# A change to a kernel

A Trainium2 kernel in Tile. Each change is traced through the code before it is run; then its result is given, and at the end why.

## The inputs

From the reference program:

~~~python
D_MODEL = 1024
BATCH = 1
SEQ = 512
DEPTH = 2
N_MIXERS = 4
EPS = 1e-6
D_FF = 2816
REL_BUCKETS = 32
REL_MAX_DIST = 2048
REL_HEADS = 8
A_HEADS = 8
A_HEAD_DIM = D_MODEL // A_HEADS
IDX_HEADS = 8
IDX_DIM = 64
TOPK_MAX = 256
Q_BLOCK = 128
A_SPLITS = (D_MODEL, 2 * D_MODEL, 3 * D_MODEL,
            3 * D_MODEL + IDX_HEADS * IDX_DIM,
            3 * D_MODEL + IDX_HEADS * IDX_DIM + IDX_DIM)
A_IN = 3 * D_MODEL + IDX_HEADS * IDX_DIM + IDX_DIM + IDX_HEADS
B_CHUNK = 128
B_HALF = 3 * D_MODEL
B_GROUPS = 8
C_KERNEL = 31
D_PAIRS = ((128, 1), (512, 4), (2048, 16))
D_NGROUPS = len(D_PAIRS)
D_HEADS = 8
D_HEAD_DIM = 64
D_BLOCK = 128
D_SPAN = D_BLOCK * max(dil for _, dil in D_PAIRS)
D_IN = 3 * D_NGROUPS * D_HEADS * D_HEAD_DIM
D_OUT = D_HEADS * D_HEAD_DIM
kernel_name = "hybrid_interleaved_dsa_gmlp_conv_dilated"
_drawn_inputs = setup_inputs
def setup_inputs(seed: int = 0) -> dict:
    key = jax.random.key(seed)
    ks = jax.random.split(key, 32)
    nrm = lambda k, shape, s: jax.random.normal(k, shape, jnp.float32) * s
    nA, nB, nC, nD = n_uses(0), n_uses(1), n_uses(2), n_uses(3)
    D = D_MODEL
    return {
        "x": nrm(ks[0], (BATCH, SEQ, D), 1.0),
        "norm_g": 1.0 + nrm(ks[1], (DEPTH, 3, D), 0.05),
        "final_g": 1.0 + nrm(ks[2], (D,), 0.05),
        "ffn_w_in": nrm(ks[3], (DEPTH, 2, D, 2 * D_FF), D ** -0.5),
        "ffn_w_out": nrm(ks[4], (DEPTH, 2, D_FF, D), D_FF ** -0.5),
        "rel_table": nrm(ks[5], (REL_BUCKETS, REL_HEADS), 0.5),
        "a_w_in": nrm(ks[6], (nA, D, A_IN), D ** -0.5),
        "a_w_out": nrm(ks[7], (nA, D, D), D ** -0.5),
        "b_w_in": nrm(ks[8], (nB, D, 2 * B_HALF), D ** -0.5),
        "b_b_in": nrm(ks[9], (nB, 2 * B_HALF), 0.02),
        "b_ln_g": 1.0 + nrm(ks[10], (nB, B_HALF), 0.05),
        "b_ln_b": nrm(ks[11], (nB, B_HALF), 0.02),
        "b_w_sp": nrm(ks[12], (nB, B_GROUPS, B_CHUNK, B_CHUNK), B_CHUNK ** -0.5),
        "b_b_sp": 1.0 + nrm(ks[13], (nB, B_GROUPS, B_CHUNK), 0.05),
        "b_w_out": nrm(ks[14], (nB, B_HALF, D), B_HALF ** -0.5),
        "c_w_pw1": nrm(ks[15], (nC, D, 2 * D), D ** -0.5),
        "c_b_pw1": nrm(ks[16], (nC, 2 * D), 0.02),
        "c_w_dw": nrm(ks[17], (nC, C_KERNEL, D), C_KERNEL ** -0.5),
        "c_b_dw": nrm(ks[18], (nC, D), 0.02),
        "c_ln_g": 1.0 + nrm(ks[19], (nC, D), 0.05),
        "c_ln_b": nrm(ks[20], (nC, D), 0.02),
        "c_w_pw2": nrm(ks[21], (nC, D, D), D ** -0.5),
        "c_b_pw2": nrm(ks[22], (nC, D), 0.02),
        "d_w_in": nrm(ks[23], (nD, D, D_IN), D ** -0.5),
        "d_w_out": nrm(ks[24], (nD, D_OUT, D), D_OUT ** -0.5),
    }
def setup_inputs(seed=0):
    import zlib
    import numpy as np
    out = dict(_drawn_inputs(seed))
    spreads = {}
    factors = {'b_b_in': 3.843, 'b_ln_g': 3.371, 'b_ln_b': 8.0, 'b_b_sp': 3.186}
    for name, (base, spread) in spreads.items():
        noise = np.random.default_rng([zlib.crc32(name.encode()), seed]).standard_normal(out[name].shape)
        drawn = base * np.exp(spread * noise) if base else spread * noise
        out[name] = __import__('jax').numpy.asarray(drawn.astype(out[name].dtype))
    for name, factor in factors.items():
        out[name] = (out[name] * factor).astype(out[name].dtype)
    return out
~~~

## The kernel

This version passes the check below. Parts that the changes do not touch are left out, as marked.

~~~python
import itertools
import math
from contextlib import ExitStack
import numpy as np
import concourse.bass as bass
import concourse.tile as tile
from concourse import mybir
from concourse.masks import make_identity
from concourse._compat import with_exitstack
F32 = mybir.dt.float32
F32R = mybir.dt.float32r
I32 = mybir.dt.int32
AF = mybir.ActivationFunctionType
ALU = mybir.AluOpType
PSUM = bass.MemoryType.PSUM
P = 128
D = 1024
S = 512
KD = D // P
NT = S // P
DFF = 2816
EPS = 1e-6
HEADS = 8
IDX_HEADS = 8
IDX_DIM = 64
TOPK = 128
BUCKETS = 32
MAX_DIST = 2048
BH = 3072
NBH = BH // P
GROUPS = 8
GT = NBH // GROUPS
MAGIC = float(0x5F3759DF)
NOT_CAUSAL = -3.0e38
TAKEN = -3.3e38
MASKED = -3.0e38
LOAD = 8
HALF = S // 2
CHUNKS = (3, 4, 3)
FFN_PLAN = "PPPP" + "SSS" + "P" * 8 + "SSSS" + "P" * 8 + "SSS" + "P" * 6
PLAN = FFN_PLAN + "P" * 37 + FFN_PLAN + FFN_PLAN + "P" * 72 + FFN_PLAN + "P" * 6
N_LOADS = sum(4 if k == "S" else 1 for k in PLAN)
N_PIECES = N_LOADS * LOAD
TBW = 640
class WeightStream:
    RINGS = {"raw": 4, "r22": 1, "w": 3, "x": 2}
    FORMS = 7
    def __init__(self, nc, pool, dram):
        self.nc, self.pool, self.dram = nc, pool, dram
        self.spool = None
        self.specs = []
        self.loads, self.units = [], []
        for kind in PLAN:
            base, n = len(self.units), len(self.loads)
            if kind == "P":
                self.loads.append(("raw", base))
                self.units.append(("P", n, 0))
            else:
                self.loads += [("raw", base + 4), ("raw", base + 4), ("r22", base + 6), ("raw", base + 5)]
                self.units += [("F", n, f) for f in range(self.FORMS)]
        self.used = {r: [] for r in self.RINGS}
        self.raw, self.conv = {}, {}
        self.sum = None
        self.loaded = self.converted = 0
        self.current, self.at = -1, LOAD
        self.half_done = False
        self.background = []
        self.pops = 1
        self.lo_engine = nc.vector
    def _free(self, ring, below):
        used, n = self.used[ring], self.RINGS[ring]
        return len(used) < n or used[-n] < below
    def _load_to(self, n, between=None):
        while self.loaded < min(n, N_LOADS):
            i = self.loaded
            ring, last = self.loads[i]
            if not self._free(ring, self.converted) or (ring == "r22" and self.spool is None):
                return
            if ring == "r22":
                t = self.spool.tile([P, LOAD * P], F32, tag="r22", bufs=1, name=f"raw{i}")
            else:
                t = self.pool.tile([P, LOAD * P], F32, tag="raw", bufs=4, name=f"raw{i}")
            self.used[ring].append(last)
            if between is None:
                self.nc.sync.dma_start(t, self.dram[i])
            else:
                half = LOAD // 2 * P
                self.nc.sync.dma_start(t[:, :half], self.dram[i, :, :half])
                between()
                self.nc.sync.dma_start(t[:, half:], self.dram[i, :, half:])
            self.raw[i] = t
            self.loaded += 1
    def _parts(self, u, ring):
        pool = self.pool if ring == "w" else self.spool
        hi = pool.tile([P, LOAD * P], F32R, tag=ring + "hi", bufs=self.RINGS[ring], name=f"whi{u}")
        lo = pool.tile([P, LOAD * P], F32R, tag=ring + "lo", bufs=self.RINGS[ring], name=f"wlo{u}")
        self.used[ring].append(u)
        self.conv[u] = (hi, lo)
        return hi, lo
    def _split(self, src, hi, lo, s=slice(0, LOAD * P)):
        self.nc.scalar.activation(hi[:, s], src[:, s], AF.Copy)
        self.lo_engine.tensor_tensor(lo[:, s], src[:, s], hi[:, s].bitcast(F32), op=ALU.subtract)
    def start(self, between):
        self._load_to(1, between)
    def first_half(self):
        hi, lo = self._parts(0, "w")
        self._split(self.raw[0], hi, lo, slice(0, LOAD // 2 * P))
        self.converted = 1
    def _source(self, i, f):
        r11, r21, r22, r12 = (self.raw.get(i + j) for j in range(4))
        tt = self.nc.vector.tensor_tensor
        if f == 0:
            return r11
        if f == 1:
            self.sum = self.spool.tile([P, LOAD * P], F32, tag="wsum", bufs=1, name=f"wsum{i}")
            tt(self.sum, r21, r22, op=ALU.add)
            return self.sum
        if f == 2:
            tt(self.sum, self.sum, r11, op=ALU.subtract)
            return self.sum
        if f == 3:
            return r12
        if f == 4:
            tt(r21, r11, r21, op=ALU.subtract)
            return r21
        if f == 5:
            tt(r12, r12, self.sum, op=ALU.subtract)
            return r12
        return r22
    def _convert_to(self, n):
        while self.converted < min(n, len(self.units)):
            u = self.converted
            kind, i, f = self.units[u]
            if kind == "F" and self.spool is None:
                break
            self._load_to(self.loaded + 4)
            rings = [r for r in ("w", "x")[:1 if kind == "P" else 2] if self._free(r, self.current)]
            if not rings:
                break
            src = self.raw[i] if kind == "P" else self._source(i, f)
            hi, lo = self._parts(u, rings[0])
            if kind == "P" and u < 3:
                for h in range(2):
                    self._split(src, hi, lo, slice(h * LOAD // 2 * P, (h + 1) * LOAD // 2 * P))
            else:
                self._split(src, hi, lo)
            self.conv.pop(u - 8, None)
            self.raw.pop(i - 8, None)
            self.converted += 1
            self._load_to(self.loaded + 4)
            if kind == "P":
                for _ in range(min(2 * self.pops, len(self.background))):
                    self.background.pop(0)()
    def _next(self):
        self.current += 1
        u = self.current
        if u:
            self._convert_to(u + 1 + min(4, u + 1))
        assert self.converted > u
        return u
    def take(self, *specs):
        if self.at == LOAD:
            u, self.at = self._next(), 0
            assert self.units[u][0] == "P"
        if self.current == 0 and self.at == LOAD // 2:
            self._split(self.raw[0], *self.conv[0], slice(LOAD // 2 * P, LOAD * P))
            self._convert_to(2)
        s = slice(self.at * P, (self.at + len(specs)) * P)
        self.at += len(specs)
        assert self.at <= LOAD
        self.specs += specs
        hi, lo = self.conv[self.current]
        return hi[:, s], lo[:, s]
    def form(self, f, specs):
        assert self.at == LOAD
        u = self._next()
        assert self.units[u][0] == "F" and self.units[u][2] == f
        if f == 0:
            self.specs += specs
        return self.conv[u]
    def background_until(self, done):
        while not done():
            self.background.pop(0)()
@with_exitstack
def tile_trunk(ctx: ExitStack, tc, specs_out, xT, wst, gT, rel, onehot, bu, bv, lng, lnb, wspT, bsp, out):
    nc = tc.nc
    const = ctx.enter_context(tc.tile_pool(name="const", bufs=1))
    wpool = ctx.enter_context(tc.tile_pool(name="wpool", bufs=1))
    small = ctx.enter_context(tc.tile_pool(name="small", bufs=1))
    psum = ctx.enter_context(tc.tile_pool(name="psum", bufs=1, space=PSUM))
    dram = ctx.enter_context(tc.tile_pool(name="dram", bufs=1, space=bass.MemoryType.DRAM))
    ctx.enter_context(tc.manual_schedule())
    counter = [0]
    def uname(s):
        counter[0] += 1
        return f"{s}_{counter[0]}"
    def pad(pool, size):
        pool.tile([P, size // 4], F32, name=uname("pad"))
    W = WeightStream(nc, wpool, wst)
    mm = nc.tensor.matmul
    def bank(tag="acc"):
        return psum.tile([P, 512], F32, tag=tag, bufs=4, name=uname(tag))
    H = [const.tile([P, S], F32, name=f"h{j}") for j in range(KD)]
    pad(const, 480)
    XH = [const.tile([P, S], F32R, name=f"xh{j}") for j in range(KD)]
    XL = [const.tile([P, S], F32R, name=f"xl{j}") for j in range(KD)]
    pad(const, 32)
    pad(small, 32)
    g_sb = const.tile([P, 7, KD], F32, name="g_sb")
# ... lines 210 to 215 left out
    ident = const.tile([P, P], F32, name="ident")
    make_identity(nc, ident)
    ones = const.tile([P, P], F32, name="ones")
    nc.vector.memset(ones, 1.0)
    ones_r = const.tile([P, P], F32R, name="ones_r")
    nc.scalar.activation(ones_r, ones, AF.Copy)
    def rsqrt(v, shape):
        i = small.tile(shape, I32, tag=f"s0_{shape[1]}", bufs=1, name=uname("nwi"))
        t = small.tile(shape, F32, tag=f"s1_{shape[1]}", bufs=1, name=uname("nwt"))
        y = small.tile(shape, F32, tag=f"nwy{shape[1]}", bufs=1, name=uname("nwy"))
        nc.vector.tensor_scalar(i, v.bitcast(I32), 1, None, op0=ALU.logical_shift_right)
        nc.vector.tensor_scalar(y.bitcast(I32), i, -1.0, MAGIC, op0=ALU.mult, op1=ALU.add)
        for _ in range(3):
            nc.vector.tensor_tensor(t, y, y, op=ALU.mult)
            nc.vector.scalar_tensor_tensor(t, t, -0.5, v, op0=ALU.mult, op1=ALU.mult)
            nc.vector.scalar_tensor_tensor(y, t, 1.5, y, op0=ALU.add, op1=ALU.mult)
        return y
    acc = [None]
    def weigh(j, norm):
        g = g_sb[:, norm, j:j + 1]
        nc.scalar.activation(XH[j], H[j], AF.Copy, scale=g)
        nc.vector.scalar_tensor_tensor(XL[j], H[j], g, XH[j].bitcast(F32), op0=ALU.mult, op1=ALU.subtract)
    def square(j, s=slice(0, S), adder=nc.vector):
        if j == 0:
            if s.start == 0:
                acc[0] = small.tile([P, S], F32, tag="acc", bufs=1, name=uname("sqacc"))
            nc.scalar.activation(acc[0][:, s], H[j][:, s], AF.Square)
        else:
            sq = small.tile([P, S], F32, tag="s0_512", bufs=1, name=uname("sq"))
            nc.scalar.activation(sq[:, s], H[j][:, s], AF.Square)
            adder.tensor_tensor(acc[0][:, s], acc[0][:, s], sq[:, s], op=ALU.add)
    def prepare(j, norm):
        weigh(j, norm)
        square(j)
    def token_scale(tag="aux"):
        ah = small.tile([P, S], F32R, tag="s0_512", bufs=1, name=uname("ah"))
        al = small.tile([P, S], F32R, tag="s1_512", bufs=1, name=uname("al"))
        nc.scalar.activation(ah, acc[0], AF.Copy)
        nc.vector.tensor_tensor(al, acc[0], ah.bitcast(F32), op=ALU.subtract)
        ps = bank(tag)
        mm(ps, ones_r, ah, start=True, stop=False)
        mm(ps, ones_r, al, start=False, stop=True)
        v = small.tile([P, S], F32, tag="ms", bufs=1, name=uname("ms"))
        nc.vector.tensor_scalar(v, ps, 1.0 / D, EPS, op0=ALU.mult, op1=ALU.add)
        return rsqrt(v, [P, S])
    def as_columns(rb):
        ps = bank("aux")
        for t in range(NT):
            nc.tensor.transpose(ps[:, t * P:(t + 1) * P], rb[:, t * P:(t + 1) * P], ident)
        c = small.tile([P, NT], F32, tag="rcol", bufs=1, name=uname("rcol"))
        nc.vector.tensor_copy(c, ps.rearrange("p (t q) -> p t q", q=P)[:, :, 0])
        return c
    def mul3(ps, w, x, first, last, **kw):
        (wh, wl), (xh, xl) = w, x
        mm(ps, wh, xh, start=first, stop=False, **kw)
        mm(ps, wh, xl, start=False, stop=False, **kw)
        mm(ps, wl, xh, start=False, stop=last, **kw)
    def x_parts(k):
        return XH[k], XL[k]
    def group(banks, cols, K, spec, parts=x_parts, hooks={}, stop=True):
        for k in range(K):
            for ps, c in zip(banks, cols):
                mul3(ps, W.take(spec(k, c)), parts(k), k == 0, stop and k == K - 1)
            if k in hooks:
                hooks[k]()
        if K in hooks:
            hooks[K]()
    def single(ps, c, K, spec, parts=x_parts):
        for k in range(K):
            mul3(ps, W.take(spec(k, c)), parts(k), k == 0, k == K - 1)
    def split(src, hi, lo):
        nc.scalar.activation(hi, src, AF.Copy)
        nc.vector.tensor_tensor(lo, src, hi.bitcast(F32), op=ALU.subtract)
    def scale_columns(ps):
        for t in range(NT):
            mm(ps[:, t:t + 1], acc[0][:, t * P:(t + 1) * P], ones[:, :1], start=True, stop=True)
        v = small.tile([P, NT], F32, tag="vcol", bufs=1, name=uname("vcol"))
        nc.vector.tensor_scalar(v, ps[:, :NT], 1.0 / D, EPS, op0=ALU.mult, op1=ALU.add)
        return rsqrt(v, [P, NT])
    def scale_rows(rc, ps):
        for t in range(NT):
            mm(ps[:, t * P:(t + 1) * P], rc[:, t:t + 1].broadcast_to([P, P]), ident, start=True, stop=True)
        rb = small.tile([P, S], F32, tag="nwy512", bufs=1, name=uname("rb"))
        rh = small.tile([P, S], F32, tag="ms", bufs=1, name=uname("rh"))
        nc.scalar.activation(rb, ps, AF.Copy)
        nc.scalar.activation(rh, ps, AF.Copy, scale=0.5)
        return rb, rh
    def ffn(layer, which, norm, finish, begin=None, hooks=None, parts=1):
        NJ = DFF // P
        KP = KD // 2
        n1, n2 = slice(0, HALF), slice(HALF, S)
        with tc.tile_pool(name=uname("ffn"), bufs=1) as fp:
            W.spool = fp
            pad(fp, 352 if begin else 448)
            TH = [fp.tile([P, 4, HALF], F32R, name=uname("th")) for _ in range(KP)]
            TL = [fp.tile([P, 4, HALF], F32R, name=uname("tl")) for _ in range(KP)]
            def gate_tile():
                return fp.tile([P, 2, S], F32, tag="gate", bufs=2, name=uname("gate"))
            def y_tiles():
                return (fp.tile([P, 2, S], F32R, tag="yh", bufs=4, name=uname("yh")),
                        fp.tile([P, 2, S], F32R, tag="yl", bufs=4, name=uname("yl")))
# ... lines 317 to 320 left out
            def sums(kp):
                xg, t = gate_tile(), gate_tile()
                for i in range(2):
                    k = 2 * kp + i
                    nc.scalar.activation(xg[:, i], H[k], AF.Copy, scale=g_sb[:, norm, k:k + 1])
                tt = nc.gpsimd.tensor_tensor
                tt(t[:, 0, n1], xg[:, 0, n2], xg[:, 0, n1], op=ALU.subtract)
                tt(t[:, 0, n2], xg[:, 1, n2], xg[:, 0, n2], op=ALU.subtract)
                tt(t[:, 1, n1], xg[:, 1, n2], t[:, 0, n1], op=ALU.subtract)
                tt(t[:, 1, n2], xg[:, 1, n1], t[:, 1, n1], op=ALU.subtract)
                split(t.rearrange("p a b -> p (a b)"), TH[kp].rearrange("p a b -> p (a b)"),
                      TL[kp].rearrange("p a b -> p (a b)"))
            def right(f, kp):
                if f in (0, 3, 5):
                    k, s = ((2 * kp, n1), (2 * kp + 1, n1), (2 * kp + 1, n2))[(0, 3, 5).index(f)]
                    return XH[k][:, s], XL[k][:, s]
                i = {1: 0, 4: 1, 2: 2, 6: 3}[f]
                return TH[kp][:, i], TL[kp][:, i]
            def spec_in(k, c):
                return ("ffn_w_in", (layer, which), k * P, [(0, c * P, P)])
            def spec_pairs(pair):
                return [spec_in(2 * kp + odd, col + pair + p)
                        for odd, col in ((0, 0), (0, NJ), (1, NJ), (1, 0)) for p in range(2) for kp in range(KP)]
            R, Y, later = {}, [], []
            def as_y(g):
                yh, yl = y_tiles()
                flat = "p a b -> p (a b)"
                nc.scalar.activation(yh.rearrange(flat), g.rearrange(flat), AF.Copy)
                later.append(lambda: nc.vector.tensor_tensor(yl.rearrange(flat), g.rearrange(flat),
                                                             yh.rearrange(flat).bitcast(F32), op=ALU.subtract))
                Y.append((yh, yl))
            def step():
                for _ in range(min(1, len(later))):
                    later.pop(0)()
            def flush():
                while later:
                    later.pop(0)()
            def plain_pairs(banks, g):
                for i in range(2):
                    nc.vector.tensor_tensor(g[:, i], banks[2 * i], R["b"], op=ALU.mult)
                nc.scalar.activation(g, g, AF.Silu)
                def up():
                    for i in range(2):
                        nc.vector.tensor_tensor(g[:, i], g[:, i], banks[2 * i + 1], op=ALU.mult)
                later.append(up)
                later.append(lambda: as_y(g))
            def two_pairs(pair, tag, between=()):
                A, B, C = bank(tag), bank(tag), bank(tag)
                g = gate_tile()
                specs = spec_pairs(pair)
                copies = {}
                def product(f, ps, first, last):
                    wh, wl = W.form(f, specs)
                    for p in range(2):
                        for kp in range(KP):
                            s = slice((p * KP + kp) * P, (p * KP + kp + 1) * P)
                            mul3(ps[:, p * HALF:(p + 1) * HALF], (wh[:, s], wl[:, s]), right(f, kp),
                                 first and kp == 0 and p == 0, last and kp == KP - 1, skip_group_check=True)
                def copy(name, ps):
                    copies[name] = fp.tile([P, S], F32, tag=name, bufs=1, name=uname(name))
                    nc.scalar.activation(copies[name], ps, AF.Copy)
                def halves(x):
                    return x.rearrange("p (q n) -> p q n", n=HALF)
                between = list(between)
                def tick():
                    if between:
                        between.pop(0)()
                    step()
                product(0, A, True, True)
                copy("m1", A)
                tick()
                product(1, C, True, True)
                copy("m5", C)
                tick()
                product(2, A, False, True)
                copy("u2", A)
                tick()
                product(3, B, True, True)
                nc.vector.tensor_tensor(g[:, :, n1], halves(B), halves(copies["m1"]), op=ALU.add)
                tick()
                product(4, A, False, True)
                copy("u3", A)
                nc.gpsimd.tensor_tensor(copies["u3"], copies["u3"], copies["m5"], op=ALU.add)
                tick()
                product(5, C, False, True)
                nc.vector.tensor_tensor(g[:, :, n2], halves(C), halves(copies["u2"]), op=ALU.add)
                nc.gpsimd.tensor_tensor(g, g, R["b"].unsqueeze(1).broadcast_to([P, 2, S]), op=ALU.mult)
                tick()
                product(6, A, False, True)
                flush()
                def up():
                    nc.vector.tensor_tensor(g[:, :, n1], g[:, :, n1], halves(A), op=ALU.mult)
                    nc.vector.tensor_tensor(g[:, :, n2], g[:, :, n2], halves(copies["u3"]), op=ALU.mult)
                later.append(lambda: nc.scalar.activation(g, g, AF.Silu))
                later.append(up)
                later.append(lambda: as_y(g))
            def scale():
                R["ps"] = R.get("ps") or bank("aux")
                R["c"] = scale_columns(R["ps"])
            def spread():
                R["b"], R["h"] = scale_rows(R["c"], R["ps"])
            banks = [bank() for _ in range(4)]
            group(banks, [0, NJ, 1, NJ + 1], KD, spec_in,
                  hooks={k: lambda k=k: (hooks[k]() if hooks else None, k == 3 and not hooks and scale(),
                                         k == 5 and not hooks and spread(), k % 2 and sums(k // 2))
                         for k in range(KD)})
            g0 = gate_tile()
            if hooks:
                R["ps"] = bank("aux")
            done, n_dp = 0, 0
            for ci, dps in enumerate(CHUNKS):
                p0, Y[:] = done, []
                done += 2 * dps
                if ci == 0:
                    done += 2
                for i in range(dps):
                    pair = 2 + 2 * n_dp
                    between = ()
                    if n_dp == 0:
                        between = [scale, spread, lambda: plain_pairs(banks, g0)]
                        between = between if hooks else between[2:]
                    two_pairs(pair, "acc" if n_dp % 2 else "aux", between)
# ... lines 443 to 445 left out
                tag0 = "acc" if n_dp % 2 else "aux"
                tag1 = "aux" if n_dp % 2 else "acc"
                def spec_out(k, c, p0=p0):
                    return ("ffn_w_out", (layer, which), (p0 + k) * P, [(0, c * P, P)])
                end = ci == len(CHUNKS) - 1
# ... lines 451 to 453 left out
                for at in range(0, S, n):
                    s = slice(at, at + n)
                    def y_parts(k):
                        return Y[k // 2][0][:, k % 2, s], Y[k // 2][1][:, k % 2, s]
                    def add(j, ps):
                        t = gate_tile()[:, 0]
                        nc.vector.tensor_tensor(t[:, s], ps[:, s], R["h"][:, s], op=ALU.mult)
                        nc.vector.tensor_tensor(H[j][:, s], H[j][:, s], t[:, s], op=ALU.add)
                        if end:
                            finish(j, s)
# ... lines 464 to 471 left out
    def load_table(oh_sb):
        rel_sb = bp.tile([BUCKETS, HEADS], F32, name="rel_sb")
        nc.gpsimd.dma_start(rel_sb, rel)
        nc.gpsimd.dma_start(oh_sb, onehot)
        return rel_sb, oh_sb
    def bias_rows(rel_sb, oh_sb, oh):
        rows = bp.tile([HEADS, TBW], F32, name="rows")
        rh = bp.tile([BUCKETS, HEADS], F32R, name="rh")
        rl = bp.tile([BUCKETS, HEADS], F32R, name="rl")
        nc.scalar.activation(oh, oh_sb, AF.Copy)
        split(rel_sb, rh, rl)
        for s in (slice(0, TBW // 2), slice(TBW // 2, TBW)):
            ps = bank("aux")
            mm(ps[:HEADS, :TBW // 2], rh, oh[:, s], start=True, stop=False)
            mm(ps[:HEADS, :TBW // 2], rl, oh[:, s], start=False, stop=True)
            nc.vector.tensor_copy(rows[:, s], ps[:HEADS, :TBW // 2])
        d = dram.tile([HEADS, P, TBW], F32, name="dist")
        nc.gpsimd.dma_start(d, rows.unsqueeze(1).broadcast_to([HEADS, P, TBW]))
        return d
    def mixer_a(dist, next_norm):
# ... lines 492 to 494 left out
        def spec_a(k, c):
            if c == "kw":
                return ("a_w_in", (0,), k * P, [(0, KI0, IDX_DIM), (IDX_DIM, WI0, IDX_HEADS)])
            return ("a_w_in", (0,), k * P, [(0, c, P)])
        with ExitStack() as stack:
            ap = stack.enter_context(tc.tile_pool(name="mixa", bufs=1))
            V = [ap.tile([P, D], F32, name=f"v{t}") for t in range(NT)]
            score = {b: ap.tile([P, (b + 1) * P], F32, name=f"score{b}") for b in range(1, NT)}
            pad(ap, 352)
            rq = ap.tile([P, NT], F32, name="rq")
            caus = ap.tile([P, P], F32, name="caus")
# ... lines 506 to 509 left out
            R = {}
            def scale():
                R["b"] = token_scale("acc")
            kw = bank()
# ... lines 514 to 516 left out
            QK = {}
            def projections(heads, tag):
                for h in heads:
                    for which in range(2):
# ... lines 521 to 524 left out
                        t = ap.tile([P, S], F32, tag="qk", bufs=12, name=uname("qk"))
# ... lines 526 to 530 left out
            def max8(b, m):
                m[0] = ap.tile([P, 8], F32, tag="m8", bufs=4, name=uname("m8"))
                nc.vector.max(m[0], score[b])
            def replace8(b, m):
                nc.vector.match_replace(out=score[b], in_to_replace=m[0], in_values=score[b], imm_value=TAKEN)
            def to_mask(b):
                nc.vector.tensor_scalar(score[b], score[b], (TAKEN + NOT_CAUSAL) / 2, MASKED,
                                        op0=ALU.is_gt, op1=ALU.mult)
                mask[b] = score[b]
            def top_k(b):
                m = [None]
                return [lambda: max8(b, m), lambda: replace8(b, m)] * (TOPK // 8) + [lambda: to_mask(b)]
            def interleave(a, b):
                pairs = [f for ab in zip(a, b) for f in ab]
                n = min(len(a), len(b))
                return pairs + a[n:] + b[n:]
            with tc.tile_pool(name="mixai", bufs=1) as ip:
                ki = ip.tile([P, S], F32, name="ki")
                kh = ip.tile([P, S], F32R, name="kh")
                kl = ip.tile([P, S], F32R, name="kl")
                wiT = ip.tile([IDX_DIM + IDX_HEADS, S], F32, name="wiT")
                wi = ip.tile([P, NT, IDX_HEADS], F32, name="wi")
# ... lines 553 to 560 left out
                for h in range(IDX_HEADS):
                    a, b = (lo, hi) if h % 2 == 0 else (hi, lo)
                    t = ip.tile([P, S], F32R, name=f"qs{h}")
# ... lines 564 to 581 left out
                def score_one(b, h):
# ... lines 583 to 588 left out
                    rl = ip.tile([P, S], F32, tag="rl", bufs=3, name=uname("rl"))
# ... lines 590 to 619 left out
            vp = stack.enter_context(tc.tile_pool(name="mixav", bufs=1))
            pad(vp, 352)
            O = {}
            first = []
            def spec_o(k, c):
                return ("a_w_out", (0,), k * P, [(0, c * P, P)])
            def out_first():
                first.extend(bank() for _ in range(4))
                for k in range(HEADS - 1):
                    while k not in O:
                        yield
                    for j in range(3):
                        mul3(first[j], W.take(spec_o(k, j)), O[k], k == 0, False)
                        yield
            fill = itertools.chain(projections(range(4, HEADS), "acc"), out_first())
            def filler(n):
                for _ in range(n):
                    next(fill, None)
            prob, tb, turned = {}, {}, {}
            def load_bias(h):
                t = vp.tile([P, S], F32, tag="tb", bufs=3, name=uname("tb"))
                nc.gpsimd.dma_start(t, bass.AP(tensor=dist.tensor, offset=dist.offset + h * P * TBW + P - 1,
                                               ap=[[TBW - 1, P], [1, S]]))
                tb[h] = t
            def logits(h, b):
# ... lines 645 to 647 left out
                lg = vp.tile([P, S], F32, tag="lg", bufs=2, name=uname("lg"))
                pr = vp.tile([P, S], F32, tag="pr", bufs=5, name=uname("pr"))
                st = vp.tile([P, 4], F32, tag="st", bufs=5, name=uname("st"))
# ... lines 651 to 658 left out
            def normalize(h, b):
                n = (b + 1) * P
                pr, st = prob[h, b]
                nc.vector.reciprocal(st[:, 3:4], st[:, 2:3])
                nc.vector.tensor_scalar(pr[:, :n], pr[:, :n], st[:, 3:4], None, op0=ALU.mult)
            def turn(h, b):
                n = (b + 1) * P
                pr, _ = prob.pop((h, b))
                ps = bank("aux")
                for j in range(b + 1):
                    nc.tensor.transpose(ps[:, j * P:(j + 1) * P], pr[:, j * P:(j + 1) * P], ident)
                pT = vp.tile([P, S], F32, tag="pT", bufs=2, name=uname("pT"))
                nc.scalar.activation(pT[:, :n], ps[:, :n], AF.Copy)
                turned[h, b] = pT
            po = [None]
            def values(h, b):
                if b == 0:
                    po[0] = first[3] if first else bank()
                pT = turned.pop((h, b))
                for j in range(b + 1):
                    mm(po[0][:, b * P:(b + 1) * P], V[j][:, h * P:(h + 1) * P], pT[:, j * P:(j + 1) * P],
                       start=j == 0, stop=j == b)
                if b == NT - 1:
                    oh = vp.tile([P, S], F32R, name=f"oh{h}")
                    ol = vp.tile([P, S], F32R, name=f"ol{h}")
                    split(po[0], oh, ol)
                    O[h] = (oh, ol)
# ... lines 686 to 707 left out
            def finish(j, ps):
                nc.vector.tensor_tensor(H[j], ps, H[j], op=ALU.add)
                prepare(j, next_norm)
# ... lines 711 to 723 left out
    def mixer_b(next_norm):
        with tc.tile_pool(name="mixb", bufs=1) as bp:
            V = [bp.tile([P, BH], F32, name=f"bv{t}") for t in range(NT)]
            wT = bp.tile([P, GROUPS, P], F32, name="wT")
            wsum = bp.tile([P, GROUPS, P], F32, name="wsum")
            bs = bp.tile([P, GROUPS, P], F32, name="bs")
            bu_sb = bp.tile([P, NBH], F32, name="bu_sb")
            lng_sb = bp.tile([P, NBH], F32, name="lng_sb")
            lnb_sb = bp.tile([P, NBH], F32, name="lnb_sb")
            stats = bp.tile([P, NT, 6, 6], F32, name="stats")
            mv = bp.tile([P, NT, 2], F32, name="mv")
            ve = bp.tile([P, NT], F32, name="ve")
            pad(bp, 96)
            R = {}
            with tc.tile_pool(name="mixbv", bufs=1) as vp:
                bias = vp.tile([P, BH], F32, name="bias")
# ... lines 740 to 748 left out
                for c in range(6):
# ... lines 750 to 769 left out
                    for t in range(NT):
                        z = vp.tile([P, 512], F32, tag="z", bufs=2, name=uname("z"))
# ... lines 772 to 782 left out
            def normalize(c, t):
                v = V[t][:, c * 512:(c + 1) * 512]
                nc.vector.tensor_scalar(v, v, mv[:, t, 0:1], rs[:, t:t + 1], op0=ALU.subtract, op1=ALU.mult)
                normed[0] += 1
            W.background += [lambda c=c, t=t: normalize(c, t) for c in range(6) for t in range(NT)]
            CH = 8
            with tc.tile_pool(name="mixbu", bufs=1) as up:
                Y = {}
                def u_part(d):
                    ps = bank("acc")
                    single(ps, d, KD, lambda k, c: ("b_w_in", (0,), k * P, [(0, c * P, P)]))
                    u = up.tile([P, S], F32, tag="u", bufs=3, name=uname("u"))
                    nc.vector.tensor_tensor(u, ps, rb, op=ALU.mult)
                    nc.scalar.activation(u, u, AF.Gelu_apprx_tanh, bias=bu_sb[:, d:d + 1])
                    return u
                def gated(d, u):
# ... lines 799 to 803 left out
                    t1 = up.tile([P, P], F32, tag="t1", bufs=2, name=uname("t1"))
                    nc.vector.scalar_tensor_tensor(t1, wsum[:, g, :], lnb_sb[:, d:d + 1], bs[:, g, :],
                                                   op0=ALU.mult, op1=ALU.add)
                    y = up.tile([P, NT, P], F32, tag="y", bufs=1, name=uname("y"))
# ... lines 808 to 812 left out
                    yh = up.tile([P, S], F32R, tag="byh", bufs=CH + 1, name=uname("byh"))
                    yl = up.tile([P, S], F32R, tag="byl", bufs=CH + 1, name=uname("byl"))
# ... lines 815 to 819 left out
                    def spec(k, c):
                        return ("b_w_out", (0,), (d0 + k) * P, [(0, c * P, P)])
# ... lines 822 to 839 left out
                out_part(NBH // CH - 1)
    def into(norm):
        return lambda j, s: prepare(j, norm)
    def behind(k):
        if k + 1 < KD:
            weigh(k + 1, 0)
        square(k, adder=nc.gpsimd)
        if k == 3:
            dist.append(bias_rows(*table))
    W.first_half()
    weigh(0, 0)
    with tc.tile_pool(name="bias", bufs=1) as bp:
        table, dist = [], []
        def begin(spare):
            oh, oh_sb = (t.rearrange("p a b -> p (a b)")[:BUCKETS, :TBW] for t in spare)
            table.extend(load_table(oh_sb.bitcast(F32)))
            table.append(oh)
# ... lines 857 to 864 left out
    def finish(j, s):
        if j < KD - 1:
            square(j, s)
        else:
            if not sq:
                sq.append(small.tile([P, S], F32, tag="s1_512", bufs=1, name="last_sq"))
            nc.scalar.activation(sq[0][:, s], H[j][:, s], AF.Square)
        nc.scalar.activation(H[j][:, s], H[j][:, s], AF.Copy, scale=g_sb[:, 6, j:j + 1])
        if s.start and j in (4, 5):
            (norm_scale if j == 4 else norm_rest)(slice(0, s.start), False)
    R = {}
    def norm_scale(s, end):
        sums = [bank("aux") for _ in range(nt)]
        for part in (acc[0], sq[0]):
            for t in range(nt):
                at = s.start + t * P
                mm(sums[t][:, :1], part[:, at:at + P], ones[:, :1], start=part is not sq[0], stop=part is sq[0])
        v = small.tile([P, nt], F32, tag="v", bufs=1, name=uname("v"))
        for t in range(nt):
            nc.vector.tensor_scalar(v[:, t:t + 1], sums[t][:, :1], 1.0 / D, EPS, op0=ALU.mult, op1=ALU.add)
        R["c"] = rsqrt(v, [P, nt])
    def norm_rest(s, end):
        rc = R["c"]
        ps = bank("aux")
# ... lines 889 to 891 left out
        rb = small.tile([P, S], F32, tag="nwy512", bufs=1, name=uname("last_rb"))
# ... lines 893 to 907 left out
def _buckets():
    m = np.arange(TBW)
    d = np.maximum(S - 1 - m, 0)
    half = BUCKETS // 2
    df = np.maximum(d, 1).astype(np.float32)
    large = half + (np.log(df / np.float32(half)) / np.float32(math.log(MAX_DIST / half))
                    * np.float32(BUCKETS - half)).astype(np.int32)
    b = np.where(d < half, d, np.minimum(large, BUCKETS - 1))
    return (np.arange(BUCKETS)[:, None] == b[None, :]).astype(np.float32)
def kernel(**inputs):
# ... lines 918 to 935 left out
    nc = bacc.Bacc("TRN2", target_bir_lowering=False, num_devices=1)
    aps = [nc.dram_tensor(f"in_{n}", v.shape, mybir.dt.from_np(v.dtype), kind="ExternalInput").ap()
           for n, v in arrays.items()]
    out = nc.dram_tensor("out_0", (KD, P, S), F32, kind="ExternalOutput").ap()
# ... lines 940 to 951 left out
~~~

## The check

Each version is built for the chip and then run in the instruction-level simulator with its race detector on. The run must end, and the outputs must be finite and agree with the reference within bounds. A version can fail by a data race, a semaphore race, a deadlock, NaN or inf, wrong values, a read of memory that it has not written, or a refusal by the build. The simulator fills memory that was never written with NaN and refuses most reads of bytes that still belong to an earlier tile. Tile gives a tile its slot at its first write; tiles of one tag take their slots in the order in which the code first writes them, while other ready work may be reordered; a deadlock over slots is found when the kernel is built.

## Change 1, to the kernel above

~~~diff
--- before.py
+++ after.py
@@ -36,14 +36,15 @@
 MASKED = -3.0e38
 LOAD = 8
 HALF = S // 2
-CHUNKS = (3, 4, 3)
-FFN_PLAN = "PPPP" + "SSS" + "P" * 8 + "SSSS" + "P" * 8 + "SSS" + "P" * 6
+PLAIN = 4
+CHUNKS = (2, 4, 3)
+FFN_PLAN = "P" * 8 + "SS" + "P" * 8 + "SSSS" + "P" * 8 + "SSS" + "P" * 6
 PLAN = FFN_PLAN + "P" * 37 + FFN_PLAN + FFN_PLAN + "P" * 72 + FFN_PLAN + "P" * 6
 N_LOADS = sum(4 if k == "S" else 1 for k in PLAN)
 N_PIECES = N_LOADS * LOAD
 TBW = 640
 class WeightStream:
-    RINGS = {"raw": 4, "r22": 1, "w": 3, "x": 2}
+    RINGS = {"raw": 4, "r22": 2, "w": 3, "x": 2}
     FORMS = 7
     def __init__(self, nc, pool, dram):
         self.nc, self.pool, self.dram = nc, pool, dram
@@ -61,8 +62,9 @@
         self.used = {r: [] for r in self.RINGS}
         self.raw, self.conv = {}, {}
         self.sum = None
+        self.source = {}
         self.loaded = self.converted = 0
-        self.current, self.at = -1, LOAD
+        self.current, self.at_unit, self.at = -1, -1, LOAD
         self.half_done = False
         self.background = []
         self.pops = 1
@@ -77,7 +79,7 @@
             if not self._free(ring, self.converted) or (ring == "r22" and self.spool is None):
                 return
             if ring == "r22":
-                t = self.spool.tile([P, LOAD * P], F32, tag="r22", bufs=1, name=f"raw{i}")
+                t = self.spool.tile([P, LOAD * P], F32, tag="r22", bufs=2, name=f"raw{i}")
             else:
                 t = self.pool.tile([P, LOAD * P], F32, tag="raw", bufs=4, name=f"raw{i}")
             self.used[ring].append(last)
@@ -106,44 +108,47 @@
         hi, lo = self._parts(0, "w")
         self._split(self.raw[0], hi, lo, slice(0, LOAD // 2 * P))
         self.converted = 1
-    def _source(self, i, f):
+    def _prepare(self, u):
+        if u in self.source or u >= len(self.units):
+            return True
+        kind, i, f = self.units[u]
+        if kind == "F" and self.spool is None:
+            return False
+        self._load_to(self.loaded + 4)
+        if kind == "P":
+            if i < self.loaded:
+                self.source[u] = self.raw[i]
+            return i < self.loaded
+        if i + (0, 2, 2, 3, 3, 3, 3)[f] >= self.loaded:
+            return False
         r11, r21, r22, r12 = (self.raw.get(i + j) for j in range(4))
         tt = self.nc.vector.tensor_tensor
-        if f == 0:
-            return r11
-        if f == 1:
-            self.sum = self.spool.tile([P, LOAD * P], F32, tag="wsum", bufs=1, name=f"wsum{i}")
-            tt(self.sum, r21, r22, op=ALU.add)
-            return self.sum
-        if f == 2:
-            tt(self.sum, self.sum, r11, op=ALU.subtract)
-            return self.sum
-        if f == 3:
-            return r12
-        if f == 4:
+        if f in (1, 2):
+            t = self.spool.tile([P, LOAD * P], F32, tag="wsum", bufs=2, name=f"wsum{u}")
+            tt(t, *((r21, r22) if f == 1 else (self.sum, r11)), op=ALU.add if f == 1 else ALU.subtract)
+            self.sum = t
+        elif f == 4:
             tt(r21, r11, r21, op=ALU.subtract)
-            return r21
-        if f == 5:
+        elif f == 5:
             tt(r12, r12, self.sum, op=ALU.subtract)
-            return r12
-        return r22
+        self.source[u] = (r11, self.sum, self.sum, r12, r21, r12, r22)[f]
+        return True
     def _convert_to(self, n):
         while self.converted < min(n, len(self.units)):
             u = self.converted
             kind, i, f = self.units[u]
-            if kind == "F" and self.spool is None:
+            rings = [r for r in ("w", "x")[:1 if kind == "P" else 2] if self._free(r, self.current)]
+            if not rings or not self._prepare(u):
                 break
-            self._load_to(self.loaded + 4)
-            rings = [r for r in ("w", "x")[:1 if kind == "P" else 2] if self._free(r, self.current)]
-            if not rings:
-                break
-            src = self.raw[i] if kind == "P" else self._source(i, f)
+            src = self.source.pop(u)
             hi, lo = self._parts(u, rings[0])
-            if kind == "P" and u < 3:
-                for h in range(2):
-                    self._split(src, hi, lo, slice(h * LOAD // 2 * P, (h + 1) * LOAD // 2 * P))
-            else:
-                self._split(src, hi, lo)
+            halves = 2 if kind == "P" and u < 3 else 1
+            for h in range(halves):
+                s = slice(h * LOAD // halves * P, (h + 1) * LOAD // halves * P)
+                self.nc.scalar.activation(hi[:, s], src[:, s], AF.Copy)
+                if h == halves - 1 and u + 1 < len(self.units) and self.units[u + 1][0] == "F":
+                    self._prepare(u + 1)
+                self.lo_engine.tensor_tensor(lo[:, s], src[:, s], hi[:, s].bitcast(F32), op=ALU.subtract)
             self.conv.pop(u - 8, None)
             self.raw.pop(i - 8, None)
             self.converted += 1
@@ -152,24 +157,30 @@
                 for _ in range(min(2 * self.pops, len(self.background))):
                     self.background.pop(0)()
     def _next(self):
-        self.current += 1
-        u = self.current
-        if u:
+        if self.current < self.at_unit + 1:
+            self.current = self.at_unit + 1
+        u = self.at_unit = self.current
+        if u and self.units[u][0] == "P":
             self._convert_to(u + 1 + min(4, u + 1))
+        if self.converted <= u:
+            self._convert_to(u + 1)
         assert self.converted > u
         return u
+    def ahead(self):
+        self.current = self.at_unit + 1
+        self._convert_to(self.current + 5)
     def take(self, *specs):
         if self.at == LOAD:
             u, self.at = self._next(), 0
             assert self.units[u][0] == "P"
-        if self.current == 0 and self.at == LOAD // 2:
+        if self.at_unit == 0 and self.at == LOAD // 2:
             self._split(self.raw[0], *self.conv[0], slice(LOAD // 2 * P, LOAD * P))
             self._convert_to(2)
         s = slice(self.at * P, (self.at + len(specs)) * P)
         self.at += len(specs)
         assert self.at <= LOAD
         self.specs += specs
-        hi, lo = self.conv[self.current]
+        hi, lo = self.conv[self.at_unit]
         return hi[:, s], lo[:, s]
     def form(self, f, specs):
         assert self.at == LOAD
@@ -318,18 +329,20 @@
             pad(fp, 256)
             if begin:
                 begin(spare)
+            def temp(name):
+                return fp.tile([P, S], F32, tag=name, bufs=1, name=uname(name))
             def sums(kp):
-                xg, t = gate_tile(), gate_tile()
+                xg, t = [temp("m1"), temp("m5")], [temp("u2"), temp("u3")]
                 for i in range(2):
                     k = 2 * kp + i
-                    nc.scalar.activation(xg[:, i], H[k], AF.Copy, scale=g_sb[:, norm, k:k + 1])
-                tt = nc.gpsimd.tensor_tensor
-                tt(t[:, 0, n1], xg[:, 0, n2], xg[:, 0, n1], op=ALU.subtract)
-                tt(t[:, 0, n2], xg[:, 1, n2], xg[:, 0, n2], op=ALU.subtract)
-                tt(t[:, 1, n1], xg[:, 1, n2], t[:, 0, n1], op=ALU.subtract)
-                tt(t[:, 1, n2], xg[:, 1, n1], t[:, 1, n1], op=ALU.subtract)
-                split(t.rearrange("p a b -> p (a b)"), TH[kp].rearrange("p a b -> p (a b)"),
-                      TL[kp].rearrange("p a b -> p (a b)"))
+                    nc.scalar.activation(xg[i], H[k], AF.Copy, scale=g_sb[:, norm, k:k + 1])
+                tt = nc.vector.tensor_tensor
+                tt(t[0][:, n1], xg[0][:, n2], xg[0][:, n1], op=ALU.subtract)
+                tt(t[0][:, n2], xg[1][:, n2], xg[0][:, n2], op=ALU.subtract)
+                tt(t[1][:, n1], xg[1][:, n2], t[0][:, n1], op=ALU.subtract)
+                tt(t[1][:, n2], xg[1][:, n1], t[1][:, n1], op=ALU.subtract)
+                for i in range(2):
+                    split(t[i], *(x[kp][:, 2 * i:2 * i + 2].rearrange("p a b -> p (a b)") for x in (TH, TL)))
             def right(f, kp):
                 if f in (0, 3, 5):
                     k, s = ((2 * kp, n1), (2 * kp + 1, n1), (2 * kp + 1, n2))[(0, 3, 5).index(f)]
@@ -355,8 +368,8 @@
             def flush():
                 while later:
                     later.pop(0)()
-            def plain_pairs(banks, g):
-                for i in range(2):
+            def plain_pairs(banks, g, begun=0):
+                for i in range(begun, 2):
                     nc.vector.tensor_tensor(g[:, i], banks[2 * i], R["b"], op=ALU.mult)
                 nc.scalar.activation(g, g, AF.Silu)
                 def up():
@@ -369,15 +382,18 @@
                 g = gate_tile()
                 specs = spec_pairs(pair)
                 copies = {}
-                def product(f, ps, first, last):
+                def product(f, ps, first, last, name=None):
                     wh, wl = W.form(f, specs)
                     for p in range(2):
                         for kp in range(KP):
                             s = slice((p * KP + kp) * P, (p * KP + kp + 1) * P)
                             mul3(ps[:, p * HALF:(p + 1) * HALF], (wh[:, s], wl[:, s]), right(f, kp),
                                  first and kp == 0 and p == 0, last and kp == KP - 1, skip_group_check=True)
+                    if name:
+                        copy(name, ps)
+                    W.ahead()
                 def copy(name, ps):
-                    copies[name] = fp.tile([P, S], F32, tag=name, bufs=1, name=uname(name))
+                    copies[name] = temp(name)
                     nc.scalar.activation(copies[name], ps, AF.Copy)
                 def halves(x):
                     return x.rearrange("p (q n) -> p q n", n=HALF)
@@ -386,25 +402,21 @@
                     if between:
                         between.pop(0)()
                     step()
-                product(0, A, True, True)
-                copy("m1", A)
+                product(0, A, True, True, "m1")
                 tick()
-                product(1, C, True, True)
-                copy("m5", C)
+                product(1, C, True, True, "m5")
                 tick()
-                product(2, A, False, True)
-                copy("u2", A)
+                product(2, A, False, True, "u2")
                 tick()
                 product(3, B, True, True)
                 nc.vector.tensor_tensor(g[:, :, n1], halves(B), halves(copies["m1"]), op=ALU.add)
                 tick()
-                product(4, A, False, True)
-                copy("u3", A)
-                nc.gpsimd.tensor_tensor(copies["u3"], copies["u3"], copies["m5"], op=ALU.add)
+                product(4, A, False, True, "u3")
+                nc.vector.tensor_tensor(copies["u3"], copies["u3"], copies["m5"], op=ALU.add)
                 tick()
                 product(5, C, False, True)
                 nc.vector.tensor_tensor(g[:, :, n2], halves(C), halves(copies["u2"]), op=ALU.add)
-                nc.gpsimd.tensor_tensor(g, g, R["b"].unsqueeze(1).broadcast_to([P, 2, S]), op=ALU.mult)
+                nc.vector.tensor_tensor(g, g, R["b"].unsqueeze(1).broadcast_to([P, 2, S]), op=ALU.mult)
                 tick()
                 product(6, A, False, True)
                 flush()
@@ -419,32 +431,61 @@
                 R["c"] = scale_columns(R["ps"])
             def spread():
                 R["b"], R["h"] = scale_rows(R["c"], R["ps"])
+            def hook(k):
+                if hooks:
+                    hooks[k]()
+                elif k in (3, 5):
+                    (scale if k == 3 else spread)()
+                if k > 4 and not hooks:
+                    sums(k - 5)
             banks = [bank() for _ in range(4)]
-            group(banks, [0, NJ, 1, NJ + 1], KD, spec_in,
-                  hooks={k: lambda k=k: (hooks[k]() if hooks else None, k == 3 and not hooks and scale(),
-                                         k == 5 and not hooks and spread(), k % 2 and sums(k // 2))
-                         for k in range(KD)})
-            g0 = gate_tile()
+            group(banks, [0, NJ, 1, NJ + 1], KD, spec_in, hooks={k: lambda k=k: hook(k) for k in range(KD)})
+            g = [gate_tile() for _ in range(2)]
+            rest = [bank("aux") for _ in range(2)]
+            if not hooks:
+                plain_pairs(banks, g[0])
+            else:
+                R["ps"] = bank("aux")
+            single(rest[0], 2, KD, spec_in)
+            sums(0) if hooks else sums(3)
+            step()
+            single(rest[1], NJ + 2, KD, spec_in)
             if hooks:
-                R["ps"] = bank("aux")
+                scale()
+                sums(1)
+            step()
+            rest.append(bank("aux"))
+            single(rest[2], 3, KD, spec_in)
+            if hooks:
+                spread()
+                nc.vector.tensor_tensor(g[1][:, 0], rest[0], R["b"], op=ALU.mult)
+                plain_pairs(banks, g[0])
+                sums(2)
+            step()
+            rest.append(bank("aux"))
+            single(rest[3], NJ + 3, KD, spec_in)
+            if hooks:
+                sums(3)
+            flush()
             done, n_dp = 0, 0
             for ci, dps in enumerate(CHUNKS):
-                p0, Y[:] = done, []
+                p0 = done
+                if ci:
+                    Y.clear()
                 done += 2 * dps
                 if ci == 0:
-                    done += 2
+                    done += PLAIN
                 for i in range(dps):
-                    pair = 2 + 2 * n_dp
+                    pair = PLAIN + 2 * n_dp
                     between = ()
                     if n_dp == 0:
-                        between = [scale, spread, lambda: plain_pairs(banks, g0)]
-                        between = between if hooks else between[2:]
-                    two_pairs(pair, "acc" if n_dp % 2 else "aux", between)
+                        between = [lambda: plain_pairs(rest, g[1], 1 if hooks else 0)]
+                    two_pairs(pair, "aux" if n_dp % 2 else "acc", between)
                     n_dp += 1
                 flush()
                 n_k = done - p0
-                tag0 = "acc" if n_dp % 2 else "aux"
-                tag1 = "aux" if n_dp % 2 else "acc"
+                tag0 = "aux" if n_dp % 2 else "acc"
+                tag1 = "acc" if n_dp % 2 else "aux"
                 def spec_out(k, c, p0=p0):
                     return ("ffn_w_out", (layer, which), (p0 + k) * P, [(0, c * P, P)])
                 end = ci == len(CHUNKS) - 1
@@ -843,7 +884,7 @@
     def behind(k):
         if k + 1 < KD:
             weigh(k + 1, 0)
-        square(k, adder=nc.gpsimd)
+        square(k)
         if k == 3:
             dist.append(bias_rows(*table))
     W.first_half()
@@ -933,7 +974,7 @@
         "wspT": c(a["b_w_sp"][0].transpose(2, 0, 1)),
         "bsp": c(a["b_b_sp"][0].reshape(GROUPS * P)),
     }
-    nc = bacc.Bacc("TRN2", target_bir_lowering=False, num_devices=1)
+    nc = bacc.Bacc("TRN2", target_bir_lowering=False, num_devices=1, dynamic_dma_scratch_size=8192)
     aps = [nc.dram_tensor(f"in_{n}", v.shape, mybir.dt.from_np(v.dtype), kind="ExternalInput").ap()
            for n, v in arrays.items()]
     out = nc.dram_tensor("out_0", (KD, P, S), F32, kind="ExternalOutput").ap()
~~~

### Trace

1. Hunks in order.
 - Constants: `PLAIN = 4`, `CHUNKS = (2, 4, 3)`, a new `FFN_PLAN`, ring `r22` 1 to 2.
 - Fields `source` and `at_unit`; `r22` tile bufs=2.
 - `_source` becomes `_prepare`, with `wsum` bufs=2 and each F source made one unit early.
 - `_convert_to` prepares unit u+1 between the hi and lo of u.
 - `_next` and `take` use `at_unit`; `ahead` is new.
 - `sums` uses tags m1, m5, u2, u3 instead of gate tiles, on vector.
 - `plain_pairs` gains `begun`; `product` copies and then calls `W.ahead()`.
 - Two gpsimd operations move to vector.
 - The ffn head gains four `single` products into aux banks; Y clearing and bank tags change.
 - `square(k)` adds on vector; DMA scratch is set to 8192.

2. Does the plan still match consumption? The group takes 4*8 = 32 pieces (4 units) and four singles take 4*8 = 32 (4 units): `"P" * 8`. Pairs: 4 + 2*9 = 22 = NJ. Chunk 0 has n_k = 4+4 = 8, so 64 output pieces, 8 units; chunk 1 has 8, 8 units; chunk 2 has 6, 6 units. All agree, and specs are still appended in use order.

3. `_prepare`, one S with units base..base+6.
 - Converting f0: hi from r11, then wsum1 = r21+r22, then lo from r11.
 - Converting f1: hi from wsum1, then wsum2 = wsum1-r11 into a second tile, then lo from the intact wsum1.
 - Converting f2 only looks up r12.
 - Converting f3: hi from r12, then r21 = r11-r21, then lo from r12, still unmodified.
 - Converting f4: hi from r21, then r12 = r12-wsum2, then lo from r21. The lo of f3 was emitted one unit earlier.
 - f5 looks up r22; f6 looks up the next r11.
 
 No source is overwritten between its hi and its lo. The next S makes its first wsum while its own f0 converts, after f5 has read wsum2.

4. Can a load take a buffer still wanted? `_free(ring, self.converted)` requires the old tile's last unit below `converted`, which is still u during the early prepare. r11 and r21 carry base+4, r12 base+5, r22 base+6, the last converting readers. Middle trip: r21 of the next S needs `converted` at least base+5, met after f4. Its f1 needs index i+2 loaded, asked first at unit base+7, when that has long been possible. If a prepare returns False it is retried by `_convert_to`.

5. Can `assert self.converted > u` fire? u=0: `first_half` sets converted=1 and `current` goes from -1 to 0. The second half of raw[0] is split before `_convert_to(2)` lets load 4 reuse that slot. For F units, `_next` falls back to `_convert_to(u + 1)` with current = u; every ring occupant is below u, so a ring is free. The raw ring of 4 exceeds the three raw tiles of one S, so its loads fit as well. No stall in the builder.

6. Does `ahead` free a slot early? It sets `current = at_unit + 1` after all of this unit's `mul3` calls are emitted, so the overwriting hi and lo follow their matmul readers in code, and Tile orders them. `conv.pop(u - 8)` with u at most at_unit+5 never removes the live unit. `take` now reads `conv[self.at_unit]`, not the advanced `current`. Closed.

7. `sums`: t[0] halves are old flat parts 0 and 1, t[1] halves parts 2 and 3; the split targets `2 * i:2 * i + 2` of TH and TL match. Each [P,2,256] slice flattens to 512 columns. Tags have one slot, but all four tiles of a call are read before the next call writes them. Non-hook: sums 0,1,2 at k=5,6,7 and 3 after the first single. Hook: 0,1,2,3 after the singles. `product(1)` comes later in both, so TH and TL are written. In the pairs, old u3 is read by `up` at the next pair's second tick, before `product(4)` copies the new one.

8. PSUM aux, hook case: rest0, rest1, ps, rest2 fill four slots (the two of `bias_rows` are already read). rest3 needs a fifth. `nc.vector.tensor_tensor(g[1][:, 0], rest[0], R["b"], ...)` precedes `single(rest[3], ...)`, and `spread` has read ps too, so an earlier slot frees. `begun=1` later skips exactly that read. Non-hook: ps is finished at k=5, leaving four slots for rest. acc: `banks` are read by `plain_pairs` and its `up`, flushed before pair 0 writes acc. Pair 1 on aux follows the reads of rest at tick 0 of pair 0. After chunks n_dp is 2, 6, 9: tag0 acc, acc, aux, each opposite to the last pair's tag. The final tags equal those of the old n_dp = 10.

9. Gate slots: in the hook case g[1] is first written before g[0]. Would the third gate block? Its first write is after `product(3)`. Ticks 0, 1, 2 have emitted `up`, `as_y` and the yl subtract of g[1], and g[0] was flushed earlier. Either slot is free. Y order: g[0] is appended by the flush at the latest (in the hook case by it), g[1] at tick 1, then the pairs; `if ci: Y.clear()` keeps chunk 0's first entry. Four y tiles in chunk 0 match bufs=4.

10. R["b"] exists before use: `spread` at k=5 precedes the non-hook `plain_pairs`; in the hook case `scale` and `spread` precede both multiplies. All squares are done after hook 7.

11. Engines: the moved operations have SBUF operands, or one PSUM operand for rest[0], which the Trainium skill's PSUM page allows on VectorE (at most one PSUM tensor input). Tiles are full-partition, so quadrants match.

12. Space: r22 adds 8*128*4 = 4096 bytes and wsum 4096, in all 8192 per partition. m1, m5, u2, u3 existed already with one slot each. The Trainium skill's SBUF page reserves 16 KiB per partition for SWDGE descriptors; setting 8192 returns 8192, exactly the growth. Does the smaller ring hold the gpsimd DMAs? The printed large one, `d`, has 8*128 = 1024 rows of 2560 bytes; at k=8 that is about 128 descriptors per engine, modest. Some other gpsimd loads are left out (lines 210 to 215, `mixer_b`), so no count is formed for them.

13. Weighing: no fault was met. The riskiest new access is the in-place `tt(r12, r12, self.sum, ...)` emitted a unit early. It is closed because the lo of f3 is emitted in the preceding trip of `_convert_to`. The halved descriptor scratch is the remaining uncertainty. The forecast is that the version passes.

Verdict before the run: it passes the check (chance of passing: 80 in 100).

### Result

The version passed the check.

## Why change 1 passed

A near version deadlocked:

~~~text
DeadlockException: Deadlock detected!
Tile aux_635_6137 (needed by I-6141, InstMatmult from kernel.py::281) is waiting for a slot of tag 'aux' of pool 'psum' (bufs=4); all of that tag's slots are held by aux_625_5981, aux_626_5982, aux_633_6077, aux_634_6107.
Tile raw118_6176 (needed by I-6177, InstDMACopy from kernel.py::87) is waiting for a slot of tag 'raw' of pool 'wpool' (bufs=4); all of that tag's slots are held by raw112_5923, raw114_5990, raw115_6036, raw116_6172.
If the tiles on a line above must be live at the same time, raise bufs= for their tag or give some of them another tag.
  line 982, in kernel: with tile.TileContext(nc) as tc:
~~~

From that version to this one:

~~~diff
--- before.py
+++ after.py
@@ -481,10 +481,10 @@
                     if n_dp == 0:
                         between = [lambda: plain_pairs(rest, g[1], 1 if hooks else 0)]
-                    two_pairs(pair, "acc" if n_dp % 2 else "aux", between)
+                    two_pairs(pair, "aux" if n_dp % 2 else "acc", between)
                     n_dp += 1
                 flush()
                 n_k = done - p0
-                tag0 = "acc" if n_dp % 2 else "aux"
-                tag1 = "aux" if n_dp % 2 else "acc"
+                tag0 = "aux" if n_dp % 2 else "acc"
+                tag1 = "acc" if n_dp % 2 else "aux"
                 def spec_out(k, c, p0=p0):
                     return ("ffn_w_out", (layer, which), (p0 + k) * P, [(0, c * P, P)])
~~~

The riskiest place is the first Strassen pair of an `ffn` call without hooks. The four plain products now sit in `rest`, four banks of tag `aux`, whose `bufs=4` are all taken. Their readers come only in `between`: `plain_pairs(rest, g[1], ...)` runs at the first `tick()`, and the `step()` in that same tick runs `up`, which reads the other two. `product(0, A, True, True, "m1")` is emitted before that tick.

In the near version `two_pairs(pair, "acc" if n_dp % 2 else "aux", between)` put `A` of pair 0 on `aux`. Its message shows `aux_635` wanted by an `InstMatmult`, with 625, 626, 633 and 634 holding every slot. Counting `uname` calls without hooks gives 625 and 626 for the first two of `rest`, 627 to 630 for `sums(3)`, 631 and 632 for the y tiles, 633 and 634 for the other two, and 635 for `A`. The vector read that would free a bank likely stands behind weight conversion emitted by `W.ahead()`; the `raw118` wait fits that.

The swap puts pair 0 on `acc`. Its four `banks` are read by `plain_pairs(banks, g[0])` and its `up` before pair 0. Pair 1 uses `aux` after `rest` was read. The rule, a slot at first write and at most `bufs` live, is shown by the message.

The trace in hindsight. The forecast was right. Step 8 decided it: `banks` flushed before pair 0 writes `acc`, and `rest` read at tick 0 of pair 0, before pair 1 writes `aux`. Steps 8 and 9 recount correctly, as do the unit counts of step 2 and the 8192 bytes of step 12. Step 13 ranked the in-place subtraction as the riskiest access, while the near version broke at the bank tags of step 8. The pass settles, for the build and the simulator, the open doubt about the halved DMA scratch and the left-out gpsimd loads of step 12; it settles nothing about them on a chip.

To carry over. When a change keeps more PSUM banks of one tag live into a pipelined section, count the live banks at the first write of the next user of that tag, and check that their readers are emitted before that write, in both the hooked and the hookless path.
